# A change to a kernel

A Trainium2 kernel in raw Bass. Each change is traced through the code before it is run; then its result is given, and at the end why.

## The inputs

From the reference program:

~~~python
D_MODEL = 1024
BATCH = 1
SEQ = 256
DEPTH = 2
F32 = jnp.float32
CHUNK = 64
N_EVEN = (DEPTH + 1) // 2
N_ODD = DEPTH // 2
NORM_EPS = 1e-6
A_Q_HEADS = 8
A_KV_HEADS = 2
A_GROUP = A_Q_HEADS // A_KV_HEADS
A_HEAD_DIM = D_MODEL // 16
A_WINDOW = 128
A_WINDOW_CHUNKS = A_WINDOW // CHUNK
B_HEADS = 4
B_DK = D_MODEL // 8
B_DV = D_MODEL // 8
C_HEADS = 8
C_DK = D_MODEL // 16
C_DV = D_MODEL // 16
C_CONV = 4
D_HEADS = 4
D_DK = D_MODEL // 16
D_DV = D_MODEL // 8
ROPE_BASE = 10000.0
MOE_GROUPS = 4
MOE_EXPERTS_PER_GROUP = 8
MOE_TOP_K = 2
MOE_HIDDEN = D_MODEL // 8
EVEN_SPLITS = (A_Q_HEADS * A_HEAD_DIM, A_KV_HEADS * A_HEAD_DIM, A_KV_HEADS * A_HEAD_DIM,
               B_HEADS * B_DK, B_HEADS * B_DK, B_HEADS * B_DV, B_HEADS * B_DV)
EVEN_IN = sum(EVEN_SPLITS)
EVEN_MIX = A_Q_HEADS * A_HEAD_DIM + B_HEADS * B_DV
C_QKV = C_HEADS * (2 * C_DK + C_DV)
ODD_IN = sum(ODD_SPLITS)
ODD_MIX = C_HEADS * C_DV + D_HEADS * D_DV
~~~

The reference program's inputs, by name, type and shape:

~~~text
x: float32 [1, 256, 1024]
mix_norm: float32 [2, 1024]
moe_norm: float32 [2, 1024]
ev_w_in: float32 [1, 1024, 2816]
ev_w_out: float32 [1, 1024, 1024]
a_q_gain: float32 [1, 64]
a_k_gain: float32 [1, 64]
a_sinks: float32 [1, 8]
b_lb_logits: float32 [3, 512]
b_out_gain: float32 [1, 128]
od_w_in: float32 [1, 1024, 3600]
od_w_out: float32 [1, 1024, 1024]
c_conv_w: float32 [1, 4, 1536]
c_a_log: float32 [1, 8]
c_dt_bias: float32 [1, 8]
c_out_gain: float32 [1, 64]
d_out_gain: float32 [1, 4, 128]
d_out_bias: float32 [1, 4, 128]
moe_w_rg: float32 [2, 1024, 4]
moe_b_rg: float32 [2, 4]
moe_w_re: float32 [2, 1024, 32]
moe_b_re: float32 [2, 32]
moe_w_gate: float32 [2, 4, 8, 1024, 128]
moe_w_up: float32 [2, 4, 8, 1024, 128]
moe_w_down: float32 [2, 4, 8, 128, 1024]
~~~

## The kernel

This version passes the check below. Parts that the changes do not touch are left out, as marked.

~~~python
from contextlib import ExitStack
import numpy as np
import concourse.bass as bass
from concourse import mybir
F32 = mybir.dt.float32
F32R = mybir.dt.float32r
U8 = mybir.dt.uint8
ALU = mybir.AluOpType
ACT = mybir.ActivationFunctionType
AX = mybir.AxisListType.X
P = 128
T = 256
NT = T // P
D = 1024
KT = D // P
CH = 64
# ... lines 17 to 19 left out
G, E = 4, 8
SLOTS = 4
SLOT = 3 * D
UNITS = 6
UNIT = D
# ... lines 25 to 36 left out
QUADS = 8
PARTS = QUADS + 1
SPILL = CAP
NTD_SLOT = 1
OV_DVE = 3 * G * E + 3
# ... lines 42 to 78 left out
OUT_CHUNKS = [("tok", 0, 384), ("tok", 384, 384), ("tok", 768, 256)]
# ... lines 80 to 84 left out
def program(nc, x, mix_norm, moe_norm, ev_w_in, ev_w_out, a_q_gain, a_k_gain, a_sinks, b_lb_logits,
# ... lines 86 to 89 left out
    with ctx:
        base = (nc.sbuf_base + 31) // 32 * 32
        top = [base]
        def at(name, shape, off, dt=F32):
            return nc.alloc_sbuf_tensor_at(name, shape, dt, offset=off)
# ... lines 95 to 103 left out
        RAW = sb("RAW", [P, SLOTS, SLOT])
# ... lines 105 to 107 left out
        X = sb("X", [P, NT, D])
# ... lines 109 to 115 left out
        RW = sb("RW", [P, 2, KT, G + G * E])
        SM = sb("SM", [P, 608])
        OVI = sb("OVI", [P, 2, 2], mybir.dt.int32)
        gb = top[0]
        top[0] += D * 4
        DGR = at("DGR", [P, NT, P], gb)
        arena = top[0]
        SINK = BC[:, 0:8]
        BCOLG, CCOLG = PT[:, 78:79], PT[:, 79:80]
        ALOG, DTB = BC[:, 72:80], BC[:, 80:88]
        RB = BC[:, 88:160].rearrange("p (l n) -> p l n", l=2)
        ident = CT[:, C_ID:C_ID + P]
        def mask(level):
            return MK[:, level, :]
        class Map:
            def __init__(self, start, end):
                self.at, self.end = start, end
            def take(self, name, shape, dt=F32):
                t = at(name, shape, self.at, dt)
                self.at += size(shape, dt)
                assert self.at <= self.end, (name, self.at, self.end)
                return t
        END = nc.sbuf_base + nc.sbuf_bytes_remaining
        m = Map(arena, END)
# ... lines 140 to 145 stand in the diff
        MKF = at("MKF", [P, len(LEVELS), P], mix)
        m = Map(mix, END)
        TA = m.take("TA", [P, NT, 768])
        GR = at("GR", [P, P], m.at)
        TB = m.take("TB", [P, NT, 1024])
        TQ = m.take("TQ", [P, 4, T])
        QR = m.take("QR", [P, 4, T])
        TF = m.take("TF", [P, 4, T])
        KH = m.take("KH", [P, 4, T])
        LB = m.take("LB", [P, 4, T])
        DL = m.take("DL", [P, 2, 4 * T])
        RST = at("RST", [P, 4 * T], m.at)
        ML = m.take("ML", [P, 2, 4 * T])
        PTS = at("PTS", [P, NT, 8, P], mix + (2 * 768 + 2 * 1024 + 4 * T) * 4)
        m = Map(base, base + SLOT * 4)
        AT = m.take("AT", [P, NT, 4, P])
        QT = m.take("QT", [P, 4, T])
        KTT = m.take("KTT", [P, 2, T])
        AXB = m.take("AXB", [P, 4, P])
        SQA = at("SQA", [P, NT, 640], hh)
        KD = at("KD", [P, NT, 2, 2, 64], hh + NT * 640 * 4)
        SB = at("SB", [P, NT, 8, P], hh)
        SQB = at("SQB", [P, NT, 4, P], gb)
# ... lines 169 to 172 left out
        CB = m.take("CB", [P, 12, T + 4])
# ... lines 174 to 183 left out
        UT = at("UT", [P, 3, 8, P], ht)
        XC = at("XC", [P, 2, 8, 64], ht + 4096)
        QC = at("QC", [P, 2, 8, 64], ht + 12288)
        YC = at("YC", [P, 8, NT, 64], gb)
        NTD = at("NTD", [P, 8, 384], base + NTD_SLOT * SLOT * 4)
# ... lines 189 to 196 left out
        SPW = at("SPW", [P, 3 * D], gb)
        m = Map(ht + 8192, hh)
        PTR = m.take("PTR", [P, 4, T], F32R)
        YH = m.take("YH", [P, D], F32R)
        HL = at("HL", [P, NT, D], hh, F32R)
        m = Map(mix, END)
        HH = m.take("HH", [P, NT, D], F32R)
        XTRA = at("XTRA", [P, 2 * D], m.at)
        HTF = m.take("HTF", [P, KT, T])
        JK = at("JK", [P, NT, D], hh)
        XTRB = m.take("XTRB", [P, 2 * D])
# ... lines 208 to 212 left out
        m.at = max(m.at, mix + (NT * 2064 + 12 * (T + 4) + 12 * T) * 4)
        XTRC = m.take("XTRC", [P, 2 * D])
        YL = m.take("YL", [P, D], F32R)
# ... lines 216 to 219 left out
        XG = at("XG", [P, 4, 2 * D], ov)
        XD = at("XD", [P, 4, D], ov + 4 * 2 * D * 4)
        PS = ctx.enter_context(nc.psum_tensor("PS", [P, 8, 512], F32))
        sems = {}
        cnt = {}
        def sem(name):
            if name not in sems:
                sems[name] = ctx.enter_context(nc.semaphore(name))
            return sems[name]
# ... lines 229 to 257 left out
        CHUNKS = (EVEN_CHUNKS, ODD_CHUNKS)
        outs_before = {}
        o = 0
        for layer in (0, 1):
            for what, chunks in (("in", CHUNKS[layer]), ("out", OUT_CHUNKS)):
                for c, (kind, _, w) in enumerate(chunks):
# ... lines 264 to 275 left out
        def bank_free(layer, what, c, n_out):
            mine = {bank_of(layer, what, c, n) for n in range(n_out)}
            last = 0
            for e in range(c):
                kind, _, w = (CHUNKS[layer] if what == "in" else OUT_CHUNKS)[e]
# ... lines 281 to 295 left out
            eng.wait_ge(sem("unit_used"), slot_units[slot_of[layer, what, c]])
        landed_value = [16 * (3 * plan[i][0] + sum(slot_at(e) == slot_at(i) for e in range(i + 1) if plan[e][1] == "in"))
                        for i in range(len(plan))]
        LATE = 4
        def out_no(u):
            for l in (0, 1):
                n = u - unit_no[slot_of[l, "out", OUT_UNITS[l][0][0]], OUT_UNITS[l][0][1]]
                if 0 <= n < 12:
                    return n
            return None
        def user_before(u):
            n = out_no(u)
            return u - LATE if n is not None and n >= UNITS + LATE else u - UNITS
        def unit_place(u):
            n = out_no(u)
            return (u if n is None or n < UNITS + LATE else u - LATE) % UNITS
        UNIT_SLOT = (1, 2)
        UNIT_RING = 4
        def ring_no(i, j):
            l = plan[i][0]
            return unit_no[i, j] - unit_no[slot_of[l, "out", OUT_UNITS[l][0][0]], OUT_UNITS[l][0][1]]
        def in_ring(i):
            return plan[i][1] == "out"
# ... lines 319 to 330 stand in the diff
        PLACE = {q: t for t, q in enumerate(ORDER)}
        def gate_ups(l, q):
            return (4 * QUADS + 2) * l + 4 * PLACE[q] + (4 if q <= 1 else 5 if q == 2 else 2)
        def downs(l, q):
            return (8 * QUADS + 6) * l + 8 * PLACE[q] + (12 if q == QUADS - 1 else 8 if q < QUADS else 2) - (6 if PLACE[q] > PLACE[QUADS] else 0)
        LAST_PIECES = ((0, 512, 2), (512, 256, 3), (768, 256, 0))
        def last_landed(eng, l, n):
            if n == 2:
                eng.wait_ge(sem("x_in0"), 16 + 64 * (l + 1))
            else:
                eng.wait_ge(sem(f"last_in{n}"), 64 * (l + 1))
        def values(l, t):
            return (2 * PARTS + 1) * l + 2 * t
        GATHER_AFTER = {0: 1, 3: 2, 5: 3}
        NTH = {0: 0, 1: 1, G: 2, 2: 3, 3: 4}
        FIRST_UNIT = {0: 0, 1: 5, 2: 15, 3: 20}
        GATHER_UNITS = 25
        def gathered_before(l, t):
            return GATHER_UNITS * l + 5 + sum(10 if g == 1 else 5 for n, g in GATHER_AFTER.items() if n < t)
        def gated_before(l, t):
            return (G + 1) * l + 1 + sum(2 if g == 1 else 1 for n, g in GATHER_AFTER.items() if n < t)
        def gathered_blocks(l, q):
            g = q // 2 if q < QUADS else 1
            return GATHER_UNITS * l + FIRST_UNIT[g] + (8 if g == 1 else 4)
        def gathered_places(l, q):
            return gathered_blocks(l, q) + (1 if q < QUADS else 2)
        def quad_landed(eng, kind, l, q):
            if kind == "gu_in":
                eng.wait_ge(sem(f"gu_in{q % 4}"), 128 * (2 * l + q // 4 + 1))
            else:
                eng.wait_ge(sem(f"dn_in{q % 2}"), 64 * ((4 - q % 2) * l + q // 2 + 1))
        @block.sync
        def _(sp):
            xv = x.rearrange("b (i p) d -> p (b i) d", p=P)
            for i in range(NT):
                sp.dma_start(X[:, i, :], xv[:, i, :]).then_inc(sem(f"x_in{i}"), 16)
            w_in, w_out = (ev_w_in, od_w_in), (ev_w_out, od_w_out)
            def overflow(l):
                sp.wait_ge(sem("m_ovi"), l + 1)
                over = sp.value_load(OVI[0:1, l, 0:1], min_val=0, max_val=1)
                with sp.If(over > 0):
                    with sp.Fori(0, G * E) as e:
                        sp.wait_ge(sem(f"ov{l}_dve"), 3 * e + 3)
                        for j, w in enumerate((moe_w_gate, moe_w_up)):
                            sp.dma_start(RAW[:, 0, j * D:(j + 1) * D],
                                         w[l].rearrange("g e (p k) f -> p (g e) (k f)", p=P)[:, bass.ds(e, 1), :]
                                         ).then_inc(sem(f"ov{l}_in"), 16)
                        sp.dma_start(RAW[:, 0, 2 * D:3 * D],
                                     moe_w_down[l].rearrange("g e p n -> p (g e) n")[:, bass.ds(e, 1), :]
                                     ).then_inc(sem(f"ov{l}_in"), 16)
                    sp.wait_ge(sem(f"ov{l}_dve"), OV_DVE)
                sp.end_ifs()
            def chunks_in(l, what):
                w = (w_in if what == "in" else w_out)[l]
                for c, (_, c0, n) in enumerate(CHUNKS[l] if what == "in" else OUT_CHUNKS):
                    i = slot_of[l, what, c]
                    if i == 2:
                        sp.dma_start(CT[:, P:], consts[:, P:]).then_inc(sem("ct_in"), 16)
                    s = slot_at(i)
                    if l and what == "in" and c < SLOTS:
                        sp.wait_ge(sem("dn"), downs(0, QUADS - 2))
                    elif i >= SLOTS:
                        sp.wait_ge(sem("unit_lo"), slot_units[before(i)])
                    raw = RAW[:, s, 0:KT * n].rearrange("p (k n) -> p k n", k=KT)
                    src = w[0, :, c0:c0 + n].rearrange("(k p) n -> p k n", p=P)
                    if i == 0:
                        sp.dma_start(raw[:, 0:2], src[:, 0:2]).then_inc(sem("first"), 16)
                        raw, src = raw[:, 2:], src[:, 2:]
                    sp.dma_start(raw, src).then_inc(sem(f"landed{s}"), 16)
            def unit_in(l, n):
                c, j = OUT_UNITS[l][n]
                _, c0, w = OUT_CHUNKS[c]
                if n >= UNIT_RING:
                    cc, jj = OUT_UNITS[l][n - UNIT_RING]
                    sp.wait_ge(sem("unit_lo"), unit_no[slot_of[l, "out", cc], jj] + 1)
                o = 768 * (n % UNIT_RING)
                sp.dma_start(RAW[:, UNIT_SLOT[l], o:o + 2 * w].rearrange("p (k n) -> p k n", k=2),
                             w_out[l][0, 2 * j * P:2 * (j + 1) * P, c0:c0 + w].rearrange("(k p) n -> p k n", p=P)
                             ).then_inc(sem(f"landed{n % UNIT_RING}"), 16)
            def first_units_in(l):
                last_in = len(CHUNKS[l]) - 1
                for c in range(last_in - 3, last_in + 1):
                    i = slot_of[l, "in", c]
                    if slot_at(i) == UNIT_SLOT[l]:
                        sp.wait_ge(sem("unit_lo"), slot_units[i])
                for c in range(last_in - 3, last_in + 1):
                    i = slot_of[l, "in", c]
                    sp.wait_ge(sem(f"landed{slot_at(i)}"), landed_value[i])
                for n in range(UNIT_RING):
                    unit_in(l, n)
            def experts_in(l):
                def load(kind, q, j, m):
                    g, e = divmod(4 * q + j, E)
                    if m < 2:
                        src = (moe_w_gate, moe_w_up)[m][l, g, e].rearrange("(p k) f -> p (k f)", p=P)
                        sp.dma_start(gate_up_raw(q, j)[:, m * D:(m + 1) * D], src).then_inc(sem(f"gu_in{q % 4}"), 16)
                    else:
                        sp.dma_start(down_raw(q, j), moe_w_down[l, g, e]).then_inc(sem(f"dn_in{q % 2}"), 16)
# ... lines 429 to 439 stand in the diff
                    for n, (c0, w, _) in enumerate(LAST_PIECES):
                        cs = slice(c0, c0 + w)
                        for j in range(4):
                            g, e = divmod(4 * q + j, E)
                            sp.dma_start(down_raw(q, j)[:, cs], moe_w_down[l, g, e][:, cs]
                                         ).then_inc(sem(("last_in0", "last_in1", "x_in0")[n]), 16)
                def down_in(q):
                    sp.wait_ge(sem("dn"), downs(l, q - 2))
                    for j in range(4):
                        load("dn_in", q, j, 2)
                def into_slot(j, ready, n):
                    sp.wait_ge(sem(ready), n)
                    for m in range(3):
                        load("gu_in" if m < 2 else "dn_in", 0, j, m)
                def chunk_free(c, j):
                    into_slot(j, "unit_lo", slot_units[slot_of[l, "in", c]])
                def ring_free(n, m):
                    c, j = OUT_UNITS[l][n]
                    sp.wait_ge(sem("unit_lo"), unit_no[slot_of[l, "out", c], j] + 1)
                    load("gu_in" if m < 2 else "dn_in", 0, UNIT_SLOT[l], m)
                def unit_free(r):
                    last = units_through[l]
                    sp.wait_ge(sem("unit_used"), max(u for u in range(last - 12, last) if unit_place(u) == r) + 1)
                def into_units(j):
                    unit_free((1, 3, 5, 1)[j])
                    unit_free((0, 2, 4, 0)[j])
                    load("gu_in", 1, j, 0)
                    load("gu_in", 1, j, 1)
                def down_into_units(j):
                    unit_free(2 + j)
                    load("dn_in", 1, j, 2)
                if l == 0:
# ... lines 472 to 476 left out
                    extra_in(2)
                    extra_in(0)
# ... lines 479 to 490 left out
                    down_into_units(1)
                else:
                    chunk_free(7, 3)
                    chunk_free(8, 0)
                    unit_in(l, 4)
                    unit_in(l, 5)
                    into_slot(1, "c_R", 2)
                    unit_in(l, 6)
                    unit_in(l, 7)
                    sp.wait_ge(sem("c_O"), 4)
                    extra_in(2)
                    extra_in(0)
                    for n in range(8, 12):
                        unit_in(l, n)
                    into_units(2)
                    down_into_units(2)
                    down_into_units(3)
                    ring_free(9, 0)
                    ring_free(10, 1)
                    ring_free(11, 2)
                    into_units(1)
                    down_into_units(0)
                    down_into_units(1)
                    into_units(0)
# ... lines 515 to 528 stand in the diff
                hot = sp.value_load(OVI[0:1, l, 1:2], min_val=0, max_val=G * E - 1)
                for j, w in enumerate((moe_w_gate, moe_w_up)):
                    sp.dma_start(SPW[:, j * D:(j + 1) * D],
                                 w[l].rearrange("g e (p k) f -> p (g e) (k f)", p=P)[:, bass.ds(hot, 1), :]
                                 ).then_inc(sem("spill_in"), 16)
                sp.dma_start(SPW[:, 2 * D:3 * D],
                             moe_w_down[l].rearrange("g e p n -> p (g e) n")[:, bass.ds(hot, 1), :]
                             ).then_inc(sem("spill_in"), 16)
            for l in range(layers):
                chunks_in(l, "in")
                first_units_in(l)
                if stop > 2 * l + 1:
                    experts_in(l)
                    overflow(l)
            ov_ = out.rearrange("b (i p) d -> p (b i) d", p=P)
            for b in range(2):
                for i in range(NT):
                    if stop == 4:
                        sp.wait_ge(sem("comb_x"), 5 + 2 * b + i)
                    else:
                        residual_ready(sp, stop)
                    cs = slice(512 * b, 512 * b + 512)
                    sp.dma_start(ov_[:, i, cs], X[:, i, cs]).then_inc(sem("out"), 16)
            sp.wait_ge(sem("out"), 64)
        def unit_views(i, j):
# ... lines 554 to 556 left out
            if in_ring(i):
                o = 768 * (ring_no(i, j) % UNIT_RING)
                return RAW[:, UNIT_SLOT[layer], o:o + 2 * w], WH[:, u, 0:2 * w], WL[:, u, 0:2 * w]
            return RAW[:, s, 2 * j * w:2 * (j + 1) * w], WH[:, u, 0:2 * w], WL[:, u, 0:2 * w]
        def split_hi(act, i, j):
# ... lines 562 to 572 left out
            raw, hi, _ = unit_views(i, j)
# ... lines 574 to 595 left out
        def project(pe, layer, what, c, inside=None):
            kind, _, w = (CHUNKS[layer] if what == "in" else OUT_CHUNKS)[c]
# ... lines 598 to 604 left out
        def project_unit(pe, layer, what, c, j, inside=None):
                kind, _, w = (CHUNKS[layer] if what == "in" else OUT_CHUNKS)[c]
# ... lines 607 to 614 left out
                for kk in range(2):
                    k = 2 * j + kk
                    for n in range(n_out):
                        bank = bank_of(layer, what, c, n)
                        if kind == "tok":
                            ts = slice(n * P, (n + 1) * P)
                            last = product(PS[:, bank, 0:w], HTH[:, k, ts], HTL[:, k, ts], wh[:, kk, :], wl[:, kk, :],
                                           k == first, k == final)
                        else:
                            cs = slice(n * P, (n + 1) * P)
                            nc.tensor.matmul(PS[:, bank, 0:T], wh[:, kk, cs], HTH[:, k, :], start=k == first, stop=False)
                            nc.tensor.matmul(PS[:, bank, 0:T], wh[:, kk, cs], HTL[:, k, :], start=False, stop=False)
                            last = nc.tensor.matmul(PS[:, bank, 0:T], wl[:, kk, cs], HTH[:, k, :], start=False,
# ... lines 628 to 667 left out
        def _(pool):
# ... lines 669 to 672 left out
            def param(dst, src):
                pool.dma_start(dst, src).then_inc(sem("par_in"), 16)
# ... lines 675 to 702 left out
            n_par += param(RB[:, :, G:], moe_b_re.rearrange("(o l) n -> o l n", o=1).to_broadcast([P, 2, G * E]))
# ... lines 704 to 716 left out
            for l in range(2):
                done(nc.gpsimd.tensor_tensor(out=RW[:, l, :, :], in0=RW[:, l, :, :],
                                             in1=bc(PT[:, 62 + 8 * l:70 + 8 * l], 2, [P, KT, G + G * E]), op=ALU.mult), "rw")
# ... lines 720 to 812 left out
        def _(act):
# ... lines 814 to 832 left out
            def lhs_hi(n, pieces):
                for at, kb, bank in pieces:
                    act.wait_ge(sem("hT_ps"), 12 * (n // 2) + 8 + at + 1)
                    done(nc.scalar.activation(HTH[:, 2 * kb:2 * kb + 2, :], PS[:, bank, :].rearrange("p (k t) -> p k t", k=2),
# ... lines 837 to 877 left out
            def router_input(l):
# ... lines 879 to 883 left out
                def squares(c):
                    _, c0, w = OUT_CHUNKS[c]
                    for i in range(NT):
                        act.wait_ge(sem("proj_ev"), outs_before[l, "out", c] + i + 1)
                        done(nc.scalar.activation(JK[:, i, :].rearrange("p (k q) -> p k q", k=KT)[:, :, c0 // KT:(c0 + w) // KT],
                                                  X[:, i, c0:c0 + w].rearrange("p (k q) -> p k q", k=KT), ACT.Square, scale=1.0 / 32,
                                                  accum_out=MSC[:, 3 * i + c:3 * i + c + 1]), "m_sq")
                def gather_hi(c):
                    _, c0, w = OUT_CHUNKS[c]
                    done(nc.scalar.activation(HH[:, :, :].rearrange("p i (k q) -> p i k q", k=KT)[:, :, :, c0 // KT:(c0 + w) // KT],
                                              X[:, :, c0:c0 + w].rearrange("p i (q k) -> p i k q", k=KT), ACT.Copy), "m_hh")
                squares(0)
                gather_hi(0)
                transposed(0)
                squares(1)
                gather_hi(1)
                transposed(1)
                transposed(2)
                squares(2)
                transposed(3)
                gather_hi(2)
            def moe(l):
                act.wait_ge(sem("m_ld"), l + 1)
                done(nc.scalar.activation(MEX, MEX, ACT.Exp), "m_ex")
                nc.scalar.activation(SIL[:, 1, 0:1], CT[:, 0:1], ACT.Silu)
                def gathered(g, units=range(5)):
                    for u in units:
                        t = GATHER_UNITS * l + FIRST_UNIT[g] + u
                        act.wait_ge(sem("g_ps"), t + 1)
                        src = PS[:, 2 + t % 2, :]
                        if g == 1 and u < 8:
                            done(nc.scalar.activation(GT[:, u, :], src[:, 0:T + SPILL], ACT.Copy, scale=GP[:, l, u:u + 1]), "g_ev")
                        elif g != 1 and u < 4:
                            nc.scalar.activation(GT[:, 2 * u, 0:T], src[:, 0:T], ACT.Copy,
                                                 scale=GP[:, l, 2 * u:2 * u + 1])
                            done(nc.scalar.activation(GT[:, 2 * u + 1, 0:T], src[:, T:2 * T], ACT.Copy,
                                                      scale=GP[:, l, 2 * u + 1:2 * u + 2]), "g_ev")
                        elif u == 9:
                            done(nc.scalar.activation(PTRS[:, :], src[:, 0:T], ACT.Copy), "g_ev")
                        else:
                            dst = PTR[:, 2 * (g % 2):2 * (g % 2) + 2, :].rearrange("p q t -> p (q t)")
                            done(nc.scalar.activation(dst, src[:, 0:2 * T], ACT.Copy), "g_ev")
                def spill_parts():
                    act.wait_ge(sem("gu"), gate_ups(l, 1) + 1)
                    done(nc.scalar.activation(GUP[:, :], PS[:, 2, 0:T], ACT.Copy), "gu_p")
                def silu(t):
                    q = ORDER[t]
                    act.wait_ge(sem("gu"), gate_ups(l, q))
                    act.wait_ge(sem("m_gs"), (G + 1) * l + NTH[q // 2] + 1)
                    if t >= 2:
                        act.wait_ge(sem("hid"), PARTS * l + t - 1)
                    o = 256 * (t % 2)
                    done(nc.scalar.activation(SIL[:, t % 2, :], PS[:, 0, o:o + P], ACT.Silu, scale=MRS[:, q:q + 1]), "silu")
                def hidden_T(t):
                    act.wait_ge(sem("hid_T"), PARTS * l + t + 1)
                    o = P * (t % 2)
                    done(nc.scalar.activation(HIDT[:, t % 2, :], PS[:, 1, o:o + P], ACT.Copy), "hid_c")
                def y_hi(t):
                    act.wait_ge(sem("comb"), 4 * (PARTS * l + t))
                    if ORDER[t] == QUADS:
                        act.wait_ge(sem("dn"), downs(l, QUADS))
                        done(nc.scalar.activation(YH[0:2 * CAP, 0:512], PS[0:2 * CAP, 2, :], ACT.Copy), "y_hi", 2)
                        return
                    if t == PARTS - 1:
                        for n, (c0, w, bank) in enumerate(LAST_PIECES):
                            act.wait_ge(sem("dn"), downs(l, QUADS - 1) - 4 * (2 - n))
                            done(nc.scalar.activation(YH[:, c0:c0 + w], PS[:, bank, 0:w], ACT.Copy), "y_hi")
# ... lines 951 to 967 left out
            def overflow(l):
                act.wait_ge(sem("m_ovi"), l + 1)
                over = act.value_load(OVI[0:1, l, 0:1], min_val=0, max_val=1)
                with act.If(over > 0):
# ... lines 972 to 974 left out
                    with act.Fori(0, G * E) as e:
# ... lines 976 to 1151 left out
            def inverse_Q(g, L):
# ... lines 1153 to 1156 left out
                else:
                    h = 2 ** L
                    both = to.rearrange("p (q a c) -> p q a c", a=2, c=h)
                    src = ps[:, 0:256].rearrange("p (q c) -> p q c", c=h)
                    if L == 1:
                        ins = nc.scalar.activation(both, bc(src, 2, [P, 256 // h, 2, h]), ACT.Copy)
                    else:
                        ins = nc.scalar.activation(both[:, :, 0, :], src, ACT.Copy)
# ... lines 1165 to 1218 left out
        def _(dve):
# ... lines 1220 to 1243 left out
            def lhs_lo(n, pieces):
                for at, kb, bank in pieces:
                    dve.wait_ge(sem("hT_hi"), 12 * (n // 2) + 8 + at + 1)
                    done(tt(HTL[:, 2 * kb:2 * kb + 2, :], PS[:, bank, :].rearrange("p (k t) -> p k t", k=2),
# ... lines 1248 to 1261 left out
            def out_add(layer, c):
                _, c0, w = OUT_CHUNKS[c]
# ... lines 1264 to 1273 left out
            def gather_lo(l, c):
                _, c0, w = OUT_CHUNKS[c]
# ... lines 1276 to 1279 left out
            def moe(l):
# ... lines 1281 to 1297 left out
                for i in range(NT):
                    ins = stt(lg[:, i, :], PS[:, LOGITS[l] + i, 0:G + G * E], RS[:, i:i + 1], RB[:, l, :], MUL, ADD)
# ... lines 1300 to 1302 left out
                link(tt(mine, el.rearrange("p i g e -> p i e g"), bc(oh, 2, [P, 2, E, G]), MUL))
                link(total(MES, mine.rearrange("p i e g -> p (i e) g")))
                ranks(es, 2, E, C_LOW8, 1.5, MSE_)
                four = [P, 2, G, E]
# ... lines 1307 to 1310 left out
                done(tt(MEX[:, 8:24].rearrange("p (i e) -> p i e", i=2), es, bc(MMX[:, 2:4], 2, [P, 2, E]), SUB), "m_ld")
# ... lines 1312 to 1317 left out
                def slots_of(g):
                    sh = [P, NT, E, CAP]
# ... lines 1320 to 1325 left out
                iota = CT[:, C_IOTA:C_IOTA + G * E]
# ... lines 1327 to 1344 left out
                link(tt(g8, ex, bc(MSU[:, 2:4], 2, [P, 2, E]), MUL))
                link(tt(MGT.rearrange("p (i g e) -> p i g e", i=2, g=G), bc(oh, 3, four), bc(g8, 2, four), MUL))
                gr = MGR.rearrange("p (i q j) -> p i q j", i=2, q=QUADS)
                nc.vector.tensor_copy(gr[:, :, :, 0:4], MGT.rearrange("p (i q j) -> p i q j", i=2, q=QUADS))
                done(nc.vector.tensor_copy(gr[:, :, :, 4:5], RS.unsqueeze(2).unsqueeze(3).to_broadcast([P, NT, QUADS, 1])), "m_gate")
                slots_of(1)
                hot = bc(MHOT, 1, [P, NT, G * E])
# ... lines 1352 to 1360 left out
                def gate_slots(g):
# ... lines 1362 to 1368 left out
                    else:
                        ps = PS[:, 1, 300:340].rearrange("p (q j) -> p q j", q=QUADS)
                        nc.vector.tensor_copy(MRS[:, QUADS:PARTS], ps[:, 0, 4:5])
                        link(tt(MSL[:, 8:40].rearrange("p (q j) -> p q j", q=QUADS), ps[:, :, 0:4],
                                MHOT.rearrange("p (q j) -> p q j", q=QUADS), MUL))
                        done(total(MGS[:, QUADS:PARTS], MSL[:, 8:40]), "m_gs")
# ... lines 1375 to 1391 left out
                def last_lo():
                    for n, (c0, w, bank) in enumerate(LAST_PIECES):
                        cs = slice(c0, c0 + w)
                        dve.wait_ge(sem("y_hi"), values(l, PARTS - 1) + n + 1)
                        done(tt(YL[:, cs], PS[:, bank, 0:w], YH[:, cs].bitcast(F32), SUB), "y_lo")
# ... lines 1397 to 1406 left out
                for t in range(PARTS):
                    if t + 1 < PARTS:
                        hidden(t + 1)
                    if ORDER[t] == QUADS:
# ... lines 1411 to 1423 left out
            def overflow(l):
                dve.wait_ge(sem("m_ovi"), l + 1)
                over = dve.value_load(OVI[0:1, l, 0:1], min_val=0, max_val=1)
                with dve.If(over > 0):
                    dve.wait_ge(sem("comb_x"), 4 * (l + 1))
                    mog = MOG.rearrange("p (i n) -> p i n", i=2)
                    done(stt(mog, bc(MHOT, 1, [P, NT, G * E]), -float(SPILL), MKY.rearrange("p (i n) -> p i n", i=2),
# ... lines 1431 to 1436 left out
                    with dve.Fori(0, G * E) as e:
                        dve.wait_ge(sem(f"ov{l}_in"), 48 * e + 48)
                        wk = RAW[:, 0, 0:2 * D].rearrange("p (m k n) -> p m k n", m=2, k=KT)
# ... lines 1440 to 1442 left out
                        for i in range(NT):
                            ins = stt(HID[:, i, :], SIL[:, i, :], MOG[:, G * E * i:G * E * (i + 1)][:, bass.ds(e, 1)],
# ... lines 1445 to 1621 left out
            def conv(c):
                dve.wait_ge(sem("proj_ev"), outs_before[1, "in", c] + 3)
                for tap in range(4):
                    for b in range(3 * c, 3 * c + 3):
                        w = PT[:, tap * 12 + b:tap * 12 + b + 1]
                        src = CB[:, b, tap:tap + T]
                        if tap == 0:
                            ins = ts(SL[:, b, :], src, w, MUL)
                        else:
                            ins = stt(SL[:, b, :], src, w, SL[:, b, :], MUL, ADD)
# ... lines 1632 to 1678 left out
            def negated(g):
# ... lines 1680 to 1687 left out
                for c in range(2):
                    rows = slice(CH * c, CH * c + CH)
                    src = NTD[rows, hs, :].rearrange("p h (a t) -> p h a t", t=CH)[:, :, c::4, :]
                    done(nc.vector.copy_predicated(YC[rows, hs, :, :],
                                                   MKC[rows, 0, :].unsqueeze(1).unsqueeze(1).to_broadcast([CH, 4, 2, CH]), src), "c_ones")
# ... lines 1693 to 1828 left out
        def _(pe):
            mm = nc.tensor.matmul
            def transposes(b, dst_src, name):
                for dst, src in dst_src:
                    last = nc.tensor.transpose(dst, src, ident)
                done(last, name)
            def lhs(src, ready, pieces):
                for i in range(NT):
                    ready(i)
                    for _, kb, bank in pieces:
                        for kk in range(2):
                            at = kk * T + i * P
                            last = nc.tensor.transpose(PS[:, bank, at:at + P], src(i, 2 * kb + kk), ident)
# ... lines 1842 to 1857 left out
            def warm(n):
                for _ in range(n):
                    mm(PS[:, 0, 0:128], ident, ident, start=True, stop=True)
            def filler(n):
                for _ in range(n):
# ... lines 1863 to 1891 left out
            def moe(l):
                pe.wait_ge(sem("rw"), 2)
                def logits(ks):
                    for k in ks:
                        if k % 2 == 0:
                            pe.wait_ge(sem("m_ht"), 4 * l + k // 2 + 1)
                        for i in range(NT):
                            last = mm(PS[:, LOGITS[l] + i, 0:G + G * E], HTF[:, k, i * P:(i + 1) * P], RW[:, l, k, :],
                                      start=k == 0, stop=k == KT - 1)
                    return last
                pe.wait_ge(sem("proj_ev"), outs_before[l, "out", 2] + NT)
                router_T(l, (6, 7))
                done(logits(range(KT)), "m_lg")
                for _ in range(3):
                    mm(PS[:, 0, :], ident, CT[:, C_DEC:C_DEC + 512], start=True, stop=True)
                pe.wait_ge(sem("m_sel"), l + 1)
                sel = MSEL.rearrange("p (i n) -> p i n", i=2)
                mm(PS[:, 5, 64:96], CT[:, C_STRIU:C_STRIU + P], sel[:, 0], start=True, stop=True)
                mm(PS[:, 5, 96:128], CT[:, C_ONES:C_ONES + P], sel[:, 0], start=True, stop=False)
                done(mm(PS[:, 5, 96:128], CT[:, C_STRIU:C_STRIU + P], sel[:, 1], start=False, stop=True), "m_pos")
                mm(PS[:, 4, 128:160], CT[:, C_ONES:C_ONES + P], sel[:, 0], start=True, stop=False)
                done(mm(PS[:, 4, 128:160], CT[:, C_ONES:C_ONES + P], sel[:, 1], start=False, stop=True), "m_pos")
                mm(PS[:, 0, :], ident, CT[:, C_DEC:C_DEC + 512], start=True, stop=True)
                def gather(g, units=range(5), behind=None):
                    pe.wait_ge(sem("m_pf"), (G + 1) * l + NTH[G if g == 1 else g] + 1)
                    o = T * (g % 2)
                    for u in units:
                        t = GATHER_UNITS * l + FIRST_UNIT[g] + u
                        if u < 2 and behind is not None:
                            pe.wait_ge(sem("y_lo"), values(l, behind) + t % 2 + 1)
                        if t >= 2:
                            pe.wait_ge(sem("g_ev"), t - 1)
                        bank = PS[:, 2 + t % 2, :]
                        if g == 1 and u < 8:
                            for n, (part, i) in enumerate((a, i) for a in (HH, HL) for i in range(NT)):
                                last = mm(bank[:, 0:T + SPILL], part[:, i, u * P:(u + 1) * P], PF[:, i, T:2 * T + SPILL],
                                          start=n == 0, stop=n == 3)
                        elif g != 1 and u < 4:
                            for kk in range(2):
                                k = 2 * u + kk
                                for n, (part, i) in enumerate((a, i) for a in (HH, HL) for i in range(NT)):
                                    last = mm(bank[:, kk * T:kk * T + T], part[:, i, k * P:(k + 1) * P], PF[:, i, o:o + T],
                                              start=n == 0, stop=n == 3)
                        elif u == 9:
                            for i in range(NT):
                                last = nc.tensor.transpose(bank[:, i * P:(i + 1) * P], PFS[:, i, :].bitcast(F32), ident)
                        else:
                            for qq in range(2):
                                for i in range(NT):
                                    last = nc.tensor.transpose(bank[:, qq * T + i * P:qq * T + (i + 1) * P],
                                                               PF[:, i, o + qq * P:o + (qq + 1) * P].bitcast(F32), ident)
                        done(last, "g_ps")
                def gates(g):
                    pe.wait_ge(sem("m_gate"), l + 1)
                    pe.wait_ge(sem("m_pf"), (G + 1) * l + NTH[g] + 1)
                    gr = MGR.rearrange("p (i n) -> p i n", i=2)
                    if g < G:
                        for q in (2 * g, 2 * g + 1):
                            for i in range(NT):
                                last = mm(PS[:, 1, 256 + 5 * q:261 + 5 * q],
                                          PF[:, i, T * (g % 2) + P * (q % 2):T * (g % 2) + P * (q % 2) + P].bitcast(F32),
                                          gr[:, i, 5 * q:5 * q + 5],
                                          start=i == 0, stop=i == NT - 1)
                    else:
                        for i in range(NT):
                            last = mm(PS[:, 1, 300:340], PFS[:, i, :].bitcast(F32), gr[:, i, :], start=i == 0, stop=i == NT - 1)
                    done(last, "m_gg")
                def gate_up(t):
                    q = ORDER[t]
                    o = P * (q % 2)
                    pe.wait_ge(sem("g_ev"), gathered_blocks(l, q))
                    quad_landed(pe, "gu_in", l, q)
                    if t:
                        pe.wait_ge(sem("hid"), PARTS * l + t)
                    for k in range(KT):
                        for j in range(4):
                            w = gate_up_raw(q, j).rearrange("p (m k n) -> p k m n", m=2, k=KT)[:, k]
                            s = slice(CAP * j, CAP * j + CAP)
                            last = mm(PS[s, 0, T * (t % 2):T * (t % 2) + T], GT[:, k, o + s.start:o + s.stop], w,
                                      start=k == 0, stop=k == KT - 1)
                            if k == KT - 1:
                                done(last, "gu")
                def spill_parts():
                    pe.wait_ge(sem("spill_in"), 48 * (l + 1))
                    pe.wait_ge(sem("g_ev"), gathered_before(l, 1))
                    pe.wait_ge(sem("y_lo"), values(l, 0) + 1)
                    w = gate_up_raw(QUADS, 0).rearrange("p (m k n) -> p k m n", m=2, k=KT)
                    for kk in range(2):
                        for j in range(4):
                            last = mm(PS[CAP * j:CAP * j + CAP, 2, 0:T], GT[:, 2 * j + kk, T:], w[:, 2 * j + kk],
                                      start=kk == 0, stop=kk == 1)
                    done(last, "gu")
                def spill_sum(t):
                    pe.wait_ge(sem("gu_p"), l + 1)
                    pe.wait_ge(sem("hid"), PARTS * l + t)
                    done(mm(PS[:, 0, T * (t % 2):T * (t % 2) + T], CT[:, C_SUM:C_SUM + P], GUP[:, :], start=True, stop=True), "gu")
                def hidden_T(t):
                    pe.wait_ge(sem("hid"), PARTS * l + t + 1)
                    pe.wait_ge(sem("m_gs"), gated_before(l, t))
                    if t >= 2:
                        pe.wait_ge(sem("hid_c"), PARTS * l + t - 1)
                    done(nc.tensor.transpose(PS[:, 1, P * (t % 2):P * (t % 2) + P], HID[:, t % 2, :], ident), "hid_T")
                def down(t):
                    q = ORDER[t]
                    pe.wait_ge(sem("hid_c"), PARTS * l + t + 1)
                    pe.wait_ge(sem("g_ev"), gathered_before(l, t))
                    if t == 1:
                        pe.wait_ge(sem("gu_p"), l + 1)
                    if q < QUADS - 1:
                        quad_landed(pe, "dn_in", l, q)
                    if q == QUADS:
# ... lines 2003 to 2008 left out
                    if q == QUADS - 1:
                        pe.wait_ge(sem("y_lo"), values(l, t))
                        for n, (c0, w, bank) in enumerate(LAST_PIECES):
                            last_landed(pe, l, n)
                            for j in range(4):
                                s = slice(CAP * j, CAP * j + CAP)
                                done(mm(PS[s, bank, 0:w], HIDT[:, t % 2, s], down_raw(q, j)[:, c0:c0 + w], start=True, stop=True), "dn")
# ... lines 2016 to 2023 left out
                def combine(t):
                    q = ORDER[t]
                    pe.wait_ge(sem("g_ev"), gathered_places(l, q))
                    if q == QUADS:
# ... lines 2028 to 2037 left out
                    if t == PARTS - 1:
                        for n, (c0, w, _) in enumerate(LAST_PIECES):
                            pe.wait_ge(sem("y_lo"), values(l, t) + n + 1)
                            for i in range(NT):
                                bank, at_ = PS[:, 4 + 2 * i + c0 // 512, c0 % 512:c0 % 512 + w], PTR[:, q % 4, i * P:(i + 1) * P]
                                mm(bank, at_, YH[:, c0:c0 + w], start=False, stop=False)
                                last = mm(bank, at_, YL[:, c0:c0 + w], start=False, stop=n != 1)
                                if n != 1:
                                    done(last, "comb")
                        return
                    for b in range(2):
                        pe.wait_ge(sem("y_lo"), values(l, t) + b + 1)
                        for i in range(NT):
                            bank, at_ = PS[:, 4 + 2 * i + b, :], PTR[:, q % 4, i * P:(i + 1) * P]
                            mm(bank, at_, YH[:, 512 * b:512 * b + 512], start=t == 0, stop=False)
                            done(mm(bank, at_, YL[:, 512 * b:512 * b + 512], start=False, stop=t == PARTS - 1), "comb")
                pe.wait_ge(sem("m_hl"), 3 * (l + 1))
                gather(0, range(4))
                gate_up(0)
                gates(0)
                gather(0, range(4, 5))
                for t in range(PARTS):
                    hidden_T(t)
                    if t == 2:
                        spill_sum(t + 1)
                    if t and t != 3:
# ... lines 2064 to 2070 stand in the diff
                    if t + 1 < PARTS and t != 2:
                        gate_up(t + 1)
                    if t == 3:
                        combine(t - 1)
                    down(t)
                    if t in GATHER_AFTER:
                        gates(GATHER_AFTER[t])
                        if GATHER_AFTER[t] == 1:
                            gates(G)
                        gather(GATHER_AFTER[t], range(10 if GATHER_AFTER[t] == 1 else 5), behind=t)
                combine(PARTS - 1)
                overflow(l)
            def overflow(l):
                pe.wait_ge(sem("m_ovi"), l + 1)
                over = pe.value_load(OVI[0:1, l, 0:1], min_val=0, max_val=1)
                with pe.If(over > 0):
                    pe.wait_ge(sem(f"ov{l}_dve"), 3)
                    for k in range(KT):
                        for i in range(NT):
                            o = (k % 2) * T + i * P
                            for part in (HH, HL):
                                last = mm(PS[:, 4 + k // 2, o:o + P], part[:, i, k * P:(k + 1) * P].bitcast(F32), ident,
                                          start=part is HH, stop=part is HL)
                    done(last, f"ov{l}_pe")
                    pe.wait_ge(sem(f"ov{l}_act"), 1)
                    with pe.Fori(0, G * E) as e:
                        pe.wait_ge(sem(f"ov{l}_dve"), 3 * e + 4)
                        for i in range(NT):
                            for k in range(KT):
                                w = RAW[:, 0, 0:2 * D].rearrange("p (m k n) -> p k m n", m=2, k=KT)[:, k]
# ... lines 2101 to 2105 left out
                        for i in range(NT):
                            for b in range(2):
                                last = mm(PS[:, 2 + 2 * i + b, :], HIDT[:, i, :], RAW[:, 0, 2 * D + 512 * b:2 * D + 512 * b + 512],
# ... lines 2109 to 2491 left out
~~~

## The check

Each version is built for the chip and then run in the instruction-level simulator with its race detector on. The run must end, and the outputs must be finite and agree with the reference within bounds. A version can fail by a data race, a semaphore race, a deadlock, NaN or inf, wrong values, a read of memory that it has not written, or a refusal by the build. The simulator fills memory that was never written with NaN and refuses most reads of bytes that still belong to an earlier tile.

## Change 1, to the kernel above

~~~diff
--- before.py
+++ after.py
@@ -140,6 +140,7 @@
         ht = m.at
         HTH = m.take("HTH", [P, KT, T], F32R)
         HTL = m.take("HTL", [P, KT, T], F32R)
+        XTRD = at("XTRD", [P, 2 * D], ht)
         hh = m.at
         H = m.take("H", [P, NT, D])
         mix = m.at
@@ -319,12 +320,12 @@
         def unit_landed(l, n):
             chunks = sum(slot_at(e) == n % UNIT_RING for e in range(slot_of[l, "out", 0]) if plan[e][1] == "in")
             return 16 * (chunks + 3 * l + n // UNIT_RING + 1)
-        GU_RING = 11
+        GU_RING = 12
         def gate_up_raw(q, j):
             if q == QUADS:
                 return SPW[:, 0:2 * D]
             s = (4 * q + j) % GU_RING
-            return RAW[:, s, 0:2 * D] if s < 4 else XG[:, s - 4, :] if s < 8 else (XTRB, XTRA, XTRC)[s - 8][:, :]
+            return RAW[:, s, 0:2 * D] if s < 4 else XG[:, s - 4, :] if s < 8 else (XTRB, XTRA, XTRC, XTRD)[s - 8][:, :]
         def down_raw(q, j):
             return SPW[:, 2 * D:3 * D] if q == QUADS else XD[:, j, :] if q % 2 else RAW[:, j, 2 * D:3 * D]
         ORDER = [0, 1, 2, QUADS, 3, 4, 5, 6, 7]
@@ -429,11 +430,11 @@
                 def extra_in(j):
                     for m in range(2):
                         load("gu_in", 2, j, m)
-                def gate_up_in(q, part=slice(0, 4)):
-                    sp.wait_ge(sem("gu"), gate_ups(l, q - 2))
-                    for e in range(4 * q + GU_RING - 8, min(4 * q + GU_RING - 4, G * E))[part]:
+                def gate_up_in(q):
+                    sp.wait_ge(sem("gu"), gate_ups(l, q - GU_RING // 4))
+                    for j in range(4):
                         for m in range(2):
-                            load("gu_in", e // 4, e % 4, m)
+                            load("gu_in", q, j, m)
                 def last_down_in():
                     q = QUADS - 1
                     sp.wait_ge(sem("dn"), downs(l, q - 2))
@@ -515,14 +516,11 @@
                     into_units(3)
                 sp.wait_ge(sem("m_lg"), l + 1)
                 extra_in(1)
+                extra_in(3)
                 spill_in(l)
-                gate_up_in(2)
-                down_in(2)
-                gate_up_in(3)
-                for q in range(4, QUADS):
-                    gate_up_in(q, slice(0, 1))
+                for q in range(3, QUADS):
+                    gate_up_in(q)
                     down_in(q - 1)
-                    gate_up_in(q, slice(1, 4))
                 last_down_in()
             def spill_in(l):
                 sp.wait_ge(sem("m_ovi"), l + 1)
@@ -2064,7 +2062,7 @@
                         combine(t - 1)
                     if t + 1 == PARTS - 1:
                         o = T * ((t + 1) % 2)
-                        for _ in range(4):
+                        for _ in range(8):
                             mm(PS[:, 0, o:o + T], ident, CT[:, C_DEC:C_DEC + T], start=True, stop=True)
                     if t == 1:
                         spill_parts()
~~~

### Trace

1. Hunks in order.
 - `XTRD` is `[P, 2 * D]` F32 at `ht`, 8192 bytes per partition.
 - `GU_RING` goes from 11 to 12, and `gate_up_raw` sends slot 11 to `XTRD`.
 - `gate_up_in(q)` loads exactly quad q after `gu` reaches `gate_ups(l, q - 3)`; the part slicing goes.
 - `experts_in` adds `extra_in(3)` after `extra_in(1)`. Its loop is now `gate_up_in(q)`, `down_in(q - 1)` for q = 3..7, with the leading calls for quad 2 removed.
 - The filler before the last part goes from 4 matmuls to 8, into `PS[:, 0, o:o + T]`.

2. Extent of `XTRD`. `HTH` is `[P, KT, T]`, which is 8*256*4 = 8192 bytes at `ht`, so `XTRD` covers exactly `HTH`. `Map(ht + 8192, hh)` holds `PTR` (4096) and `YH` (4096), starting at the byte where `XTRD` ends. `UT` and `XC` also lie in those bytes, but they belong to the mixers. Lines 189 to 196, 208 to 212 and 216 to 219 are left out, so a further buffer at `ht` cannot be excluded from print; none is visible. The map pointer does not move, so no space is added.

3. Is `HTH` still being read when `extra_in(3)` writes it? SP waits `sp.wait_ge(sem("m_lg"), l + 1)` first. That increment sits on the last logits matmul, and PE reached it after `pe.wait_ge(sem("proj_ev"), outs_before[l, "out", 2] + NT)`, behind the output projections that read `HTH`. The Trainium skill states that matmuls start and complete in program order, so those reads have ended. `gather_hi` and the logits matmuls use `HH` and `HTF`, not `HTH`. DVE's `lhs_lo` takes part in producing `HTL`, which the same projections consume; its PE wait is among left-out lines, and the change does not alter it.

4. Who next overwrites `XTRD`? Its residents are e = 11 (quad 2, j = 3) and e = 23 (quad 5, j = 3); e = 35 does not exist. In layer 1, ACT's `lhs_hi` waits for `hT_ps`, incremented by later PE transposes. Those come after PE's `gate_up` of quad 5 in its stream, so the old reads precede the new `HTH` writes. Layer 1 repeats the `m_lg` order with value 2.

5. Ring by hand: quads 0, 3 and 6 use slots 0-3 (RAW); quads 1, 4 and 7 use 4-7 (XG); quads 2 and 5 use 8-11 (XTRB, XTRA, XTRC, XTRD). A quad therefore replaces the one three earlier. `gate_ups(0, q)` is 4, 8, 13, 18, 22 for q = 0..4. PE's increments agree: 4, 8, then `spill_parts` 9, quad 2 gives 13, `spill_sum` 14, quad 3 gives 18, quad 4 gives 22. Quads 3..7 wait for exactly these values, after the old slot's reader. Layer 1 adds 34, matching eight quads plus two.

6. Does quad 2 get all its loads? `extra_in(2)` and `extra_in(0)` stand in each branch, then j = 1 and j = 3. Four experts times two loads times 16 makes 128 on `gu_in2`, which is what `quad_landed` asks in layer 0. Previously e = 11 came through `gate_up_in(2)`, whose range was 11..14; those four are now `extra_in(3)` plus quad 3's first three. Nothing is loaded twice or omitted.

7. Can a later quad's increments satisfy an earlier wait on the shared `gu_in` semaphores? Quad 4 shares with quad 0 and is issued only after gu 8; PE passed quad 0's wait before. Quads 5, 6 and 7 are issued at 13, 18 and 22, after quads 1, 2 and 3. The layer-1 loads follow layer 0's waits as well. No mixed count remains.

8. Removed waits: `gate_up_in(2)` waited for `gate_ups(l, 0)`, now carried by `gate_up_in(3)`. `down_in(2)` still waits for `downs(l, 0)`, only later in the queue. Each `down_in(q - 1)` keeps its `downs(l, q - 3)` wait, and down halves `RAW[:, j, 2 * D:3 * D]` are disjoint from gate-up halves.

9. Is there a cycle with SP? First trip: `gate_up_in(3)` needs quad 0, already loaded. `down_in(2)` needs part 0's down, preceded by quad 1's gate-up, also loaded. For q = 4, `down_in(3)` needs quad 1's down; before it PE runs `spill_parts` and quad 2's gate-up, whose inputs SP has issued. Middle, q = 5: `down_in(4)` needs quad 2's down; `down_in(2)` is already issued, and t = 2 skips `gate_up`. For q = 6, gu 18 needs quad 3, and `down_in(5)` needs quad 3's down after quad 4's gate-up. Last, q = 7: gu 22, then `down_in(6)` needs quad 4's down behind quad 5's gate-up; `last_down_in` needs quad 5's down behind quad 6's gate-up. All loads were issued earlier, so the queue drains.

10. Quad 7 now occupies all of XG, whereas before slots 4 and 5 ended with e = 26 and 27 in quad 6. The `into_units` tests show XG overlaying the unit buffers, so can layer 1 write those units while quad 7 is being read? The first four layer-1 chunks are issued after `sp.wait_ge(sem("dn"), downs(0, QUADS - 2))`. At t = 7 PE issues `gate_up(8)`, quad 7, before `down(7)`, quad 6. Thus raw weights arrive only after quad 7's gate-up has ended; converting them needs that arrival, although the split's own wait is left out. The same value covers RAW, whose last gate-up user is quad 6.

11. Filler at t = 7: o = 0 in bank 0. Earlier in that trip `hidden_T(7)` waits for `hid` at `PARTS * l + 8`, so the hidden stages of parts 6 and 7 have finished with both halves of bank 0. `silu(8)` waits for gate-ups that come after the filler. Eight instructions write the same region as four did, and quad 7's gate-up begins with `start=k == 0`, replacing the data.

12. Operands: `XTRD` is an SBUF F32 tensor with the same width and view as `XTRC`, DMA-written and read by matmul. Its float32 name is never used for the F32R projection reads, and `HTH` is rewritten under its own name before those.

13. No printed line yields a fault. The riskiest new access is the quad 2, j = 3 DMA into `HTH`'s bytes; the `m_lg` wait closes it on the input side and PE order on the output side. The remaining doubt is a hidden buffer at `ht`. A pass is forecast.

Verdict before the run: it passes the check (chance of passing: 83 in 100).

### Result

The version failed with a data race.

~~~text
RaceCondition: Single-core race (core 0)
WRITE(SPW_112) without proper synchronization with prior op WRITE(XTRD_66) that updates gu_in2 to 112, but this WRITE only waited on gu_in2 >= 64. Both are SDMA packets (numbered per (queue, engine) ring, over the whole run, in the order their producers registered them): prior is packets on HWDGE queue of SP (qSPDynamicHW) engines 0,1,2,3,4,5,6,7,8,9,10,11,12,13,14,15 (#54 on engine 0); current is packets on HWDGE queue of SP (qSPDynamicHW) engines 0,1,2,3,4,5,6,7,8,9,10,11,12,13,14,15 (#57 on engine 0): same ring (engine 0), but no packet from #54 up to (not including) #57 carries DMB or WB,  [cut]
Prior Instruction I-226 :  SP DMACopy out=[dt.float32@XTRD_66_set:[[2048, 128], [1, 1024]]] in=[dt.float32@moe_w_gate_set+1441792:[[1024, 128], [1, 1024]]] queue=qSPDynamicHW mode=Copy oob_is_err=True cce_op=AluOpType.bypass single_packet=False ant_dge_precooked=True  update:S[gu_in2]+=16
Current Instruction I-243 :  SP DMACopy out=[dt.float32@SPW_112_set+1024:[[3072, 128], [1, 1024]], R64[SP_bcreg0_lo:SP_bcreg0_hi]] in=[dt.float32@moe_w_up_set:R[SP_tmp_240][[1024, 128], [1, 1024]], R64[SP_bcreg0_lo:SP_bcreg0_hi]] queue=qSPDynamicHW mode=Copy oob_is_err=True cce_op=AluOpType.bypass single_packet=False ant_dge_precooked=True  update:S[spill_in]+=16
~~~

## Trying a fix

The prior write is the DMA of quad 2, j = 3 into `XTRD`, raising `gu_in2` to 112; the current one loads the spill's up half into `SPW` from column 1024, having waited only for 64. The message is cut. `SPW` starts at `gb`; `ht` lies 4096 bytes later, so `SPW[:, D:3 * D]` is exactly `XTRD`. The line placing `XTRD` at `ht` set this off, aided by `extra_in(3)`: two live weight sets share bytes. Quad 5's `XTRD` load has the same slip: gu does not cover `down(3)`, which uses the spill's down weights. Each tenant must finish before the next arrives. No free space is printed, so ordering is mended: quad 2's gate-up, then `spill_parts`, then the spill's down, then quad 5. Quad 2's `gu` total becomes 12.

~~~diff
--- before.py
+++ after.py
@@ -332,5 +332,5 @@
         PLACE = {q: t for t, q in enumerate(ORDER)}
         def gate_ups(l, q):
-            return (4 * QUADS + 2) * l + 4 * PLACE[q] + (4 if q <= 1 else 5 if q == 2 else 2)
+            return (4 * QUADS + 2) * l + 4 * PLACE[q] + (4 if q <= 2 else 2)
         def downs(l, q):
             return (8 * QUADS + 6) * l + 8 * PLACE[q] + (12 if q == QUADS - 1 else 8 if q < QUADS else 2) - (6 if PLACE[q] > PLACE[QUADS] else 0)
@@ -433,4 +433,6 @@
                 def gate_up_in(q):
                     sp.wait_ge(sem("gu"), gate_ups(l, q - GU_RING // 4))
+                    if q == 5:
+                        sp.wait_ge(sem("dn"), downs(l, QUADS))
                     for j in range(4):
                         for m in range(2):
@@ -526,4 +528,5 @@
                 sp.wait_ge(sem("m_ovi"), l + 1)
                 hot = sp.value_load(OVI[0:1, l, 1:2], min_val=0, max_val=G * E - 1)
+                sp.wait_ge(sem("gu"), gate_ups(l, 2))
                 for j, w in enumerate((moe_w_gate, moe_w_up)):
                     sp.dma_start(SPW[:, j * D:(j + 1) * D],
@@ -923,5 +926,5 @@
                             done(nc.scalar.activation(dst, src[:, 0:2 * T], ACT.Copy), "g_ev")
                 def spill_parts():
-                    act.wait_ge(sem("gu"), gate_ups(l, 1) + 1)
+                    act.wait_ge(sem("gu"), gate_ups(l, 2) + 1)
                     done(nc.scalar.activation(GUP[:, :], PS[:, 2, 0:T], ACT.Copy), "gu_p")
                 def silu(t):
@@ -2065,8 +2068,8 @@
                         for _ in range(8):
                             mm(PS[:, 0, o:o + T], ident, CT[:, C_DEC:C_DEC + T], start=True, stop=True)
+                    if t + 1 < PARTS and t != 2:
+                        gate_up(t + 1)
                     if t == 1:
                         spill_parts()
-                    if t + 1 < PARTS and t != 2:
-                        gate_up(t + 1)
                     if t == 3:
                         combine(t - 1)
~~~

Spill loads now wait for gu 12, behind quad 2's last read of `XTRD`; quad 5 also waits for dn 26, behind the spill's down. Counts run 4, 8, 12, spill 13, sum 14, then 18, so later totals stand. Quad 2 needs no spill data and `down(3)` needs no load queued after quad 5's wait, so no cycle is visible. Left-out ACT or DVE lines that assume the old order, or another hidden tenant of `ht`, are the remaining risk. Chance of passing: 77 in 100.

The patched version passed the check.

The pass bears out the cure: spill weights and `XTRD`'s quads 2 and 5 now take turns. It was not run on a chip. It gives up loading the spill while quad 2's weights wait, and orders more than needed: the gate load into `SPW[:, 0:D]` and quad 5's first three experts share no bytes with the other tenant, yet wait. That dn 26 covers the spill's down rests partly on left-out lines 2003 to 2008; no run tested that hunk alone.

## Why change 1 failed

The Trainium skill's page on DMA states that sharing a queue does not order a later DMA behind an earlier one's writes; a wait on the first one's completion semaphore does. Before the change no printed line loaded weights into these bytes beside the spill's: expert 11 went to `RAW` slot 0 behind `gate_ups(l, 0)`. A wait in SP alone would not do, since `spill_parts` ran before quad 2's `gate_up`. A chip would be harmed: one set of weights is overwritten, or mixed.

The trace in hindsight. Step 2 went wrong. It compared `XTRD` with `HTH` and the map after it and closed with "a further buffer at `ht` cannot be excluded from print; none is visible". One was visible: `SPW` starts below `ht` and runs 8192 bytes past it. Only buffers placed at `ht` or above it were considered, though `Map(ht + 8192, hh)` starts just where `SPW` ends.

The diff of change 1 puts `extra_in(3)` directly before `spill_in`, yet no step compared their destinations. Step 4 asked who next overwrites `XTRD` and named only expert 23 and layer 1's `HTH` writes; `spill_in` overwrites it in the same layer. Step 13 repeats the miss; the `m_lg` wait closes only the `HTH` reads.

Steps 4 and 5 also passed over a second clash: quad 5's release at `gu` 13 follows the old slot's reader, but not the spill part's down at t = 3. No run showed this clash; the patched version waits for that down as well.

The counts in steps 5 to 7 hold for the failing version; the patched version lowers quad 2's total. Step 10's claim that XG overlays the unit buffers is an inference from the waits and loads in `into_units`; the offsets of the unit buffers are left out.

To carry over. When a new buffer is placed at a fixed offset, compare its byte range with every printed fixed-offset buffer, including those that begin below it and run into it, and check which are live together. If the destinations of two DMAs overlap, the engine that issues the second must know the first one complete before it issues it, for example by a wait on the first one's semaphore, directly or through a reader that waited for it, even when both use one queue; data of the first that is still needed must have been read by then.
